# Split-precision projections, global and local attention, and a seven-product output projection

A Trainium2 kernel in Tile, and a series of changes to it. Each change is traced through the code, then its result is given.

`chunk1` projects the sample tokens, the first prompt columns and the meta tokens; `chunk2` projects the remaining prompt columns. `strips` streams weight strips in four chunks, splits each into a high and a low F32R part or reloads a low part stored earlier, and sums three TensorE products per contraction tile in PSUM. `attend` and its local variants form scores, subtract the maximum, exponentiate, multiply by the values, gate with `z` and store to the DRAM tiles `yd`; intermediate keys, values, queries and gates pass between the phases through other DRAM tiles. `outproj` multiplies `yd` by `w_out` in seven block products that are combined by sums, and works off the last local blocks among its first steps. Order comes from dependencies recorded as the code is traced, and from tagged pool slots that a later tile takes once every access to the earlier one is done.

## The inputs

The reference program's inputs, by name, type and shape:

~~~text
x_prompt: float32 [1, 1024, 2048]
x_sample: float32 [1, 256, 2048]
meta_tokens: float32 [16, 2048]
norm_w: float32 [1, 2048]
w_in: float32 [1, 2048, 6656]
q_norm_a: float32 [1, 128]
k_norm_a: float32 [1, 128]
q_norm_b: float32 [1, 128]
k_norm_b: float32 [1, 128]
rpb: float32 [1, 8, 15, 31]
w_out: float32 [1, 2048, 2048]
~~~

## The kernel

This version passes the check below. Parts that the changes do not touch are left out, as marked.

~~~python
from contextlib import ExitStack
import numpy as np
import concourse.bacc as bacc
import concourse.bass as bass
import concourse.bass_isa as bass_isa
import concourse.tile as tile
from concourse import mybir
from concourse.bass_utils import run_bass_kernel_spmd
from concourse.masks import make_identity
F32 = mybir.dt.float32
F32R = mybir.dt.float32r
AF = mybir.ActivationFunctionType
ALU = mybir.AluOpType
RED = bass_isa.ReduceOp
PSUM = bass.MemoryType.PSUM
DRAM = bass.MemoryType.DRAM
P = 128
DM = 2048
KT = 16
NMETA = 16
M3 = 3 * NMETA
ML = 4 * NMETA
NS = 256
NP = 1024
# ... lines 25 to 27 left out
NB = 512
NT2 = 272
NX = 560
ALIGN = 128
NH = 8
EPS = 1e-6
SCALE = 128 ** -0.5
NEG = -1e30
QB = 256
WIN0 = (0, 1, 3, 4)
HALF = 192
WTYPE = (0, 1, 1, 2)
FILL = 1
WCH = 4
LAG = 6
TH = (NP + NS) // 2
NT = TH // P
FB = 512
FH = DM // 2
QA, KA, VA, ZA, QB_, KB, VB, ZB = 0, 8, 10, 12, 20, 28, 36, 44
AGAIN = {KA, VA, ZA} | {a + h for a in (QB_, KB, VB, ZB) for h in range(4, 8)}
class Kern:
    def __init__(self, tc, io):
        self.tc, self.nc, self.io = tc, tc.nc, io
    def split(self, hi, lo, full):
        nc = self.nc
        self.hi = nc.scalar.copy(hi, full).ins
        return nc.vector.tensor_tensor(out=lo, in0=full, in1=hi.bitcast(F32), op=ALU.subtract).ins
    def rsqrt(self, ms, n):
        nc = self.nc
        l = self.ev.tile([P, n], F32, tag="ev", name="rs_l")
        nc.scalar.activation(l[:], ms, AF.Ln)
        r0 = self.ev.tile([P, n], F32, tag="ev", name="rs_r0")
# ... lines 61 to 65 left out
    def start_chunk(self, T):
        self.xs, self.xraw = {}, {}
        self.scale = self.rb, self.eb = [self.one.tile([P, T], F32, tag=n, name=n) for n in ("rb", "eb")]
    def load_x(self, kt):
        if kt < KT and kt not in self.xraw:
            r = self.xr.tile([P, T1], F32, tag="xr", name="xr")
            self.nc.sync.dma_start(r[:], self.io["x1"][:, kt, :])
            self.xraw[kt] = r[:]
# ... lines 74 to 80 left out
    def get_x(self, kt):
        nc = self.nc
        if kt not in self.xs:
# ... lines 84 to 86 left out
            t = self.x.tile([P, 2, T1], F32R, tag="x", name="x", align_bytes=ALIGN)
# ... lines 88 to 102 left out
    def load_x2(self, kt):
# ... lines 104 to 106 left out
        for i in range(2):
            r = self.xr.tile([P, T1], F32, tag="xr", name="xq")
# ... lines 109 to 123 left out
    def load_all_x(self):
        nc = self.nc
        for kt in range(KT):
            w = self.nw[:, kt:kt + 1]
            self.xs[kt] = []
            ta = self.x.tile([P, 2, NB], F32R, tag="xa", name="x", align_bytes=ALIGN)
            tb = self.xb.tile([P, NX], F32R, tag="xb", name="xb", align_bytes=ALIGN)
# ... lines 131 to 150 left out
    def strips(self, jobs, getx):
        nc, tc = self.nc, self.tc
        out = [[pool.tile([P, 512], F32, tag=tag, name="pp") for pool, tag in pools] for _, _, pools in jobs]
        for c in range(KT // WCH):
            ws = []
            for s, _, _ in jobs:
                with tc.high_priority(offset=self.woff):
                    w = self.raw.tile([P, WCH, P], F32, tag="raw", name="wr")
                    single = self.projected == 2 and c == 0 and not self.second
                    for i in range(0, WCH, 1 if single else WCH):
                        e = i + (1 if single else WCH)
                        self.lastw = nc.sync.dma_start(w[:, i:e], self.io["w_in"][s][:, c * WCH + i:c * WCH + e, :]).ins
                    wh = self.w.tile([P, WCH, P], F32R, tag="wh", name="wh")
                    wl = self.w.tile([P, WCH, P], F32R, tag="wl", name="wl")
                    if self.second and s not in AGAIN:
                        nc.sync.dma_start(wl[:].bitcast(F32), self.wld[s][:, c * WCH:(c + 1) * WCH, :])
                        nc.scalar.copy(wh[:], w[:])
                    else:
                        for i in range(0, WCH, 1 if single else WCH):
                            e = i + (1 if single else WCH)
                            self.lastsplit = self.split(wh[:, i:e], wl[:, i:e], w[:, i:e])
                            self.lasthi = self.hi
                ws.append((wh, wl))
                if not self.second and s not in AGAIN:
                    nc.sync.dma_start(self.wld[s][:, c * WCH:(c + 1) * WCH, :], wl[:].bitcast(F32))
            for b in range(len(jobs[0][1])):
                for k in range(WCH):
                    kt = c * WCH + k
                    xh, xl = getx(kt)[b]
                    first, last = kt == 0, kt == KT - 1
                    for (wh, wl), ps, (_, blocks, _) in zip(ws, out, jobs):
                        p, n = ps[b], blocks[b][1]
                        nc.tensor.matmul(p[:, :n], wh[:, k, :], xh[:, :n], start=first, stop=False)
                        nc.tensor.matmul(p[:, :n], wh[:, k, :], xl[:, :n], start=False, stop=False)
                        nc.tensor.matmul(p[:, :n], wl[:, k, :], xh[:, :n], start=False, stop=last)
        return out
    def qk_evac(self, ps, o, n, wc, rope, segs, full=None):
        nc = self.nc
        ms = self.ev.tile([P, n], F32, tag="ev", name="ms")
        nc.scalar.activation(ms[:], ps[:, :n], AF.Square, scale=P ** -0.5)
        m2 = self.ev.tile([P, n], F32, tag="ev", name="m2")
        nc.gpsimd.partition_all_reduce(m2[:], ms[:], P, RED.add)
        nc.vector.tensor_tensor(out=m2[:], in0=m2[:], in1=self.eb[:, o:o + n], op=ALU.add)
        if rope is not None:
            t = self.ev.tile([P, n], F32, tag="ev", name="t")
            nc.scalar.activation(t[:], ps[:, :n], AF.Copy, scale=wc)
            ts = self.ev.tile([P, n], F32, tag="ev", name="ts")
# ... lines 198 to 214 left out
    def v_rows(self, ps, o, n):
        vt = self.ev.tile([P, n], F32, tag="ev", name="vt")
        self.nc.vector.tensor_tensor(out=vt[:], in0=ps[:, :n], in1=self.rb[:, o:o + n], op=ALU.mult)
        return vt
    def v_turn(self, vt, offs, m=P):
        tp = self.tp.tile([P, 4, P], F32, tag="tp", name="tp")
        for i, o in enumerate(offs):
            self.nc.tensor.transpose(tp[:m, i, :], vt[:, o:o + m], self.ident[:])
        return tp[:m, :len(offs), :]
    def z_evac(self, ps, o, n, segs):
        nc = self.nc
        z = self.ev.tile([P, n], F32, tag="ev", name="z")
        nc.vector.tensor_tensor(out=z[:], in0=ps[:, :n], in1=self.rb[:, o:o + n], op=ALU.mult)
        a = self.ev.tile([P, n], F32, tag="ev", name="za")
# ... lines 229 to 235 left out
    def meta_scores(self, pm, meta, qh, ql, scale):
        nc = self.nc
        nc.tensor.matmul(pm[:ML + M3], meta, qh, start=True, stop=False)
        nc.tensor.matmul(pm[:ML + M3], meta, ql, start=False, stop=True)
        sm, sl = (self.sm.tile([M3, QB], F32, tag=n, name=n) for n in ("Sm", "Sl"))
        nc.scalar.activation(sl[:], pm[ML:ML + M3], AF.Copy, scale=scale)
        nc.vector.scalar_tensor_tensor(out=sm[:], in0=pm[:M3], scalar=scale, in1=sl[:], op0=ALU.mult, op1=ALU.add)
        return sm
    def all_max(self, m1, sm):
        nc = self.nc
        nc.vector.tensor_tensor(out=m1[:NMETA], in0=m1[:NMETA], in1=sm[:NMETA], op=ALU.max)
        ma = self.t.tile([P, QB], F32, tag="t", name="ma")
        nc.gpsimd.partition_all_reduce(ma[:], m1[:], P, RED.max)
        return ma
    def meta_probs(self, sm, ma, es):
        nc = self.nc
        nc.vector.tensor_tensor(out=sm[:], in0=sm[:], in1=ma[:M3], op=ALU.subtract)
        nc.scalar.activation(sm[:], sm[:], AF.Exp, scale=es)
        pm3 = self.pms[self.npm % 2]
        self.npm += 1
        nc.scalar.copy(pm3[:M3], sm[:])
        nc.vector.tensor_tensor(out=pm3[32:M3], in0=sm[32:M3], in1=pm3[32:M3].bitcast(F32), op=ALU.subtract)
        return pm3
    def all_sum(self, a1, sm):
        nc = self.nc
        nc.vector.tensor_tensor(out=a1[:NMETA], in0=a1[:NMETA], in1=sm[:NMETA], op=ALU.add)
        tot = self.t.tile([P, QB], F32, tag="t", name="tot")
        nc.gpsimd.partition_all_reduce(tot[:], a1[:], P, RED.add)
        return tot
    def put_y(self, po, tot, zs, ydst):
        nc = self.nc
        r = self.t.tile([P, QB], F32, tag="t", name="r")
        nc.scalar.activation(r[:], tot[:], AF.Ln)
        nc.scalar.activation(r[:], r[:], AF.Exp, scale=-1.0)
        nc.vector.tensor_tensor(out=tot[:], in0=tot[:], in1=r[:], op=ALU.mult)
        nc.vector.scalar_tensor_tensor(out=r[:], in0=tot[:], scalar=2.0, in1=r[:], op0=ALU.subtract, op1=ALU.mult)
        y = self.y.tile([P, QB], F32, tag="y", name="y")
        if len(zs.shape) == 3:
            nc.vector.tensor_tensor(out=y[:].rearrange("p (g r) -> p g r", g=4), in0=po[:].rearrange("p (g r) -> p g r", g=4),
                                    in1=zs, op=ALU.mult)
        else:
            nc.vector.tensor_tensor(out=y[:], in0=po[:], in1=zs, op=ALU.mult)
        nc.vector.scalar_tensor_tensor(out=y[:], in0=y[:], scalar=-1.0, in1=r[:], op0=ALU.mult, op1=ALU.mult)
        nc.sync.dma_start(ydst, y[:].rearrange("p (g r) -> p g r", g=ydst.shape[1]))
    def attend(self, q, zs, keys, meta, vals, vmeta, ydst):
        nc = self.nc
        nt = len(keys)
        qh, ql = q[:, 0, :], q[:, 1, :]
        S = []
        mx = None
        for p in range(nt // 2):
            ps = self.sp.tile([P, 2, QB], F32, tag="sp", name="sp")
            for i in range(2):
                kh, kl = keys[2 * p + i]
                nc.tensor.matmul(ps[:, i, :], kh, qh, start=True, stop=False)
                nc.tensor.matmul(ps[:, i, :], kh, ql, start=False, stop=False)
                nc.tensor.matmul(ps[:, i, :], kl, qh, start=False, stop=True)
            s = self.s.tile([P, 2, QB], F32, tag="S", name="S")
            nc.scalar.copy(s[:], ps[:])
            S.append(s)
            if p == 1:
                mx = self.mx.tile([P, 2, QB], F32, tag="mx", name="mx")
                nc.vector.tensor_tensor(out=mx[:], in0=S[0][:], in1=ps[:], op=ALU.max)
            elif p > 1:
                nc.vector.tensor_tensor(out=mx[:], in0=mx[:], in1=ps[:], op=ALU.max)
        pm = self.sp.tile([P, 2, QB], F32, tag="sp", name="sm_ps")
        sm = self.meta_scores(pm[:, 0, :], meta, qh, ql, 1.0)
        src = S[0] if mx is None else mx
        m1 = self.t.tile([P, QB], F32, tag="t", name="m1")
        nc.vector.tensor_tensor(out=m1[:], in0=src[:, 0, :], in1=src[:, 1, :], op=ALU.max)
        ma = self.all_max(m1, sm)
        mb = ma[:].unsqueeze(1).to_broadcast([P, 2, QB])
        for p in range(nt // 2):
            s = S[p][:]
            nc.vector.tensor_tensor(out=s, in0=s, in1=mb, op=ALU.subtract)
            nc.scalar.activation(s, s, AF.Exp, scale=SCALE)
            if p == 1:
                acc = self.mx.tile([P, 2, QB], F32, tag="mx", name="acc")
                nc.vector.tensor_tensor(out=acc[:], in0=S[0][:], in1=S[1][:], op=ALU.add)
            elif p > 1:
                nc.vector.tensor_tensor(out=acc[:], in0=acc[:], in1=s, op=ALU.add)
        pm3 = self.meta_probs(sm, ma, SCALE)
        src = S[0] if nt == 2 else acc
        a1 = self.t.tile([P, QB], F32, tag="t", name="a1")
        nc.vector.tensor_tensor(out=a1[:], in0=src[:, 0, :], in1=src[:, 1, :], op=ALU.add)
        tot = self.all_sum(a1, sm)
        po = self.op.tile([P, QB], F32, tag="po", name="po")
        for j in range(nt):
            p, i = divmod(j, 2)
            if i == 0:
                ph = self.ph.tile([P, 2, QB], F32R, tag="ph", name="ph", align_bytes=ALIGN)
                pl = self.ph.tile([P, 2, QB], F32R, tag="pl", name="pl", align_bytes=ALIGN)
                self.split(ph[:], pl[:], S[p][:])
            vh, vl = vals[j]
            nc.tensor.matmul(po[:], vh, ph[:, i, :], start=j == 0, stop=False)
            nc.tensor.matmul(po[:], vl, ph[:, i, :], start=False, stop=False)
            nc.tensor.matmul(po[:], vh, pl[:, i, :], start=False, stop=False)
        nc.tensor.matmul(po[:], vmeta, pm3[:], start=False, stop=True)
        self.put_y(po, tot, zs, ydst)
    def attend_sample(self, q, zs, k, km, vals, vmeta, tab, ydst):
        nc = self.nc
        ps = self.sp.tile([P, 2, QB], F32, tag="sp", name="sp")
# ... lines 338 to 340 left out
        pm = self.sp.tile([P, 2, QB], F32, tag="sp", name="sm_ps")
        nc.tensor.matmul(pm[:M3, 0, :], km, q, start=True, stop=True)
        sm = self.sm.tile([M3, QB], F32, tag="Sm", name="Sm")
        nc.scalar.activation(sm[:], pm[:M3, 0, :], AF.Copy, scale=SCALE)
        s = self.s.tile([P, 2, QB], F32, tag="S", name="S")
# ... lines 346 to 348 left out
        def ap(t, off, dims):
            return bass.AP(t.tensor, t.offset + off, [list(t.ap[0])] + dims)
        def gather(name, op):
            m = self.t.tile([P, QB], F32, tag="t", name=name)
            nc.vector.tensor_copy(ap(m[:], 0, [[192, 2], [1, 64]]), ap(s, 0, [[320, 2], [1, 64]]))
            nc.vector.tensor_tensor(out=m[:, 64:192], in0=s[:, 64:192], in1=s[:, 192:320], op=op)
            return m
# ... lines 356 to 361 left out
        po = self.op.tile([P, QB], F32, tag="po", name="po")
# ... lines 363 to 366 left out
    def attend_strip(self, q, qf, zs, k, meta, vals, vmeta, tab, w, ydst):
# ... lines 368 to 371 left out
        pa = self.sp.tile([P, 2, QB], F32, tag="sp", name="sp")
        pb = self.sp.tile([P, 2, QB], F32, tag="sp", name="sp")
        sa = self.s.tile([P, 2, QB], F32, tag="S", name="S")
        sb = self.s.tile([P, 2, QB], F32, tag="S", name="S")
        pa, pb, sa, sb = (x[:].rearrange("p a b -> p (a b)") for x in (pa, pb, sa, sb))
        def part(a, b, t):
            return (a[:, :P], b[:, :192], b[:, 192:384], a[:, P:2 * P])[t]
# ... lines 379 to 389 left out
        def ap(t, off, dims):
            return bass.AP(t.tensor, t.offset + off, [list(t.ap[0])] + dims)
        def gather(name, op):
            m = self.t.tile([P, QB], F32, tag="t", name=name)
# ... lines 394 to 406 left out
        po = self.op.tile([P, QB], F32, tag="po", name="po")
# ... lines 408 to 412 left out
    def bias_table(self, h, name, shape):
        tab = self.tab.tile([P, *shape], F32, tag="bt", name=name)
        with self.tc.issue_after(self.lastw):
            self.nc.sync.dma_start(tab[:], self.io[name][h])
        return tab
    def rows_out(self, vt, n, dst, o):
        nc = self.nc
        for a in range(0, n, 4 * P):
            offs = range(a, min(n, a + 4 * P), P)
            full = [x for x in offs if x + P <= n]
            t = self.ev.tile([P, 4, P], F32, tag="ev", name="vl")
            tp = self.tp.tile([P, 4, P], F32, tag="tp", name="tp")
# ... lines 425 to 430 left out
            if f < len(offs):
                m = n - offs[f]
                t = self.ev.tile([m, P], F32, tag="ev", name="vl")
                nc.scalar.copy(t[:], tp[:m, f, :])
                nc.sync.dma_start(dst[o + n - m:o + n], t[:])
    def copy_km(self, k):
        km = self.k.tile([P, 8, NMETA], F32R, tag="km", name="km")[:, :7]
        for i, c, n in ((0, 0, 4), (1, 4, 3)):
            self.nc.scalar.copy(km[:, c:c + n], k[:, i, :].bitcast(F32).unsqueeze(1).to_broadcast([P, n, NMETA]))
        return km.rearrange("p c m -> p (c m)")
    def load_vm(self, g):
        self.nc.sync.dma_start(self.vm3[:M3].bitcast(F32), self.vmd[g][:])
        return self.vm3
    def meta_tiles(self):
        self.npm = 0
        self.pms = [self.mt.tile([P, QB], F32R, tag=f"Pm{i}", name="Pm") for i in range(2)]
        self.vm3 = self.mt.tile([P, P], F32R, tag="vm", name="vm3")
        for t in (*self.pms, self.vm3):
            self.nc.gpsimd.memset(t[:].bitcast(F32), 0.0)
# ... lines 450 to 465 left out
    def w_sums(self):
        nc, w = self.nc, self.io["w_out"]
        def sub(out, a, b):
            nc.vector.tensor_tensor(out=out, in0=a, in1=b, op=ALU.subtract)
        for k in range(8):
            for o in range(0, FH, FB):
                q = {}
                for n, j, c in (("12", k, FH + o), ("11", k, o), ("22", 8 + k, FH + o), ("21", 8 + k, o)):
                    r = self.xr.tile([P, FB], F32, tag="xr", name="wq")
                    nc.sync.dma_start(r[:], w[:, j, c:c + FB])
                    q[n] = r[:]
                yield
                with self.tc.issue_after(self.lastsplit):
                    sub(q["11"], q["12"], q["11"])
                    sub(q["12"], q["22"], q["12"])
                    sub(q["22"], q["22"], q["11"])
                    sub(q["21"], q["22"], q["21"])
                for n, p in (("11", 5), ("12", 7), ("22", 6), ("21", 4)):
                    nc.sync.dma_start(self.td[p][:, k, o:o + FB], q[n])
                yield
    def chunk1(self):
        nc, io = self.nc, self.io
        self.woff, self.second, self.projected, self.sums = 0, False, 0, self.w_sums()
        self.scale2 = [self.one2.tile([P, T2], F32, tag=n, name=n) for n in ("rb2", "eb2")]
        self.xsq = {}
        self.start_chunk(T1)
        nc.sync.dma_start(self.nw[:], io["norm_w"])
        self.load_x(0)
        rope = self.tab.tile([P, 2, T1], F32, tag="bt", name="rope")
        ct, st = rope[:, 0, :], rope[:, 1, :]
        B0, BQ = (0, T1), (0, NS + C1P)
        PM = NS + C1P
        def kb_strip(s, g, wc):
            kf = self.k.tile([P, T1], F32, tag="k1", name="kcf")
            def evac(ps):
                self.qk_evac(ps[0], 0, T1, wc, None, [], kf[:])
                nc.sync.dma_start(self.kfd[g][:], kf[:, NS:])
                km = self.k.tile([P, 8, NMETA], F32, tag="km", name="kmf")[:, :3]
                nc.scalar.copy(km, kf[:, PM:].unsqueeze(1).to_broadcast([P, 3, NMETA]))
                return kf, km.rearrange("p c m -> p (c m)")
            return s, [B0], evac
        def qb_strip(s, h, wc):
            q = self.s.tile([P, 2, QB], F32, tag="S", name="qs")
            q = q[:].rearrange("p a b -> p (a b)")
            def evac(ps):
                o, n = BQ
                self.qk_evac(ps[0], o, n, wc, None, [], q[:, :n])
                nc.sync.dma_start(self.qfd[h][:], q[:, NS:n])
                return q[:, :NS]
            return s, [BQ], evac
        def k_strip(s, g, wc, rope):
            kt_ = self.k.tile([P, 2, T1], F32R, tag="k1", name="kc1")
            def evac(ps):
                self.qk_evac(ps[0], 0, T1, wc, (ct, st) if rope else None, [(0, T1, kt_[:, 0, :], kt_[:, 1, :])])
                nc.sync.dma_start(self.kd[g][:], kt_[:, :, NS:].bitcast(F32))
                return kt_, self.copy_km(kt_[:, :, PM:])
            return s, [B0], evac
        def v_strip(s, g):
            loc = g > 1
            vs = self.v.tile([P, 2 if loc else 4, P], F32 if loc else F32R, tag="v0", name="vs")
            vm = self.v.tile([NMETA, 2, P], F32R, tag="vm1", name="vm")
            def evac(ps):
                vt = self.v_rows(ps[0], *B0)
                self.split(vm[:, 0:1, :], vm[:, 1:2, :], self.v_turn(vt, [PM], NMETA))
                if loc:
                    nc.scalar.copy(vs[:], self.v_turn(vt, [0, P]))
                else:
                    self.split(vs[:, :2, :], vs[:, 2:, :], self.v_turn(vt, [0, P]))
                self.rows_out(vt[:, NS:PM], C1P, self.vn[g], 0)
                for i, j in enumerate((0, 1, 0)):
                    nc.sync.dma_start(self.vmd[g][NMETA * i:NMETA * (i + 1)], vm[:, j, :].bitcast(F32))
                return vs, self.load_vm(g)
            return s, [B0], evac
        def q_strip(s, h, wc, rope):
            q = self.s.tile([P, 2, QB], F32R, tag="S", name="qs")
            def evac(ps):
                o, n = BQ
                qp = [self.ev.tile([P, C1P], F32R, tag="ev", name="qp") for _ in range(2)]
                self.qk_evac(ps[0], o, n, wc, (ct[:, o:o + n], st[:, o:o + n]) if rope else None,
                             [(0, NS, q[:, 0, :], q[:, 1, :]), (NS, C1P, qp[0][:], qp[1][:])])
                for i in range(2):
                    nc.sync.dma_start(self.qd[h][:, i, :], qp[i][:].bitcast(F32))
                return q
            return s, [BQ], evac
        def z_strip(s, h):
            z = self.mx.tile([P, QB], F32, tag="mx", name="zs")
            def evac(ps):
                zp = self.ev.tile([P, C1P], F32, tag="ev", name="zp")
                self.z_evac(ps[0], *BQ, [(0, NS, z[:]), (NS, C1P, zp[:])])
                nc.sync.dma_start(self.zd[h][:, :C1P], zp[:])
                return z
            return s, [BQ], evac
        def run(h, q, z, k, v, vm, tab):
            k, km = k
            ydst = self.yd[h // 8][:, NP // P:, h % 8, :]
            if tab is not None:
                self.attend_sample(q, z[:], k, km, v, vm[:], tab, ydst)
                return
            keys = [(k[:, 0, P * j:P * j + P], k[:, 1, P * j:P * j + P]) for j in range(2)]
            self.attend(q, z[:], keys, km, [(v[:, j, :], v[:, 2 + j, :]) for j in range(2)], vm[:], ydst)
        pr = self.project
        kw, qw, kwb, qwb = (self.nqkw[:, i:i + 1] for i in (1, 0, 3, 2))
        for g in range(2):
            if g == 0:
                self.consts = [(self.qkw[:], io["qkw"]), (ct, io["ropec"][:, :T1]), (st, io["ropes"][:, :T1])]
                k, (v, vm) = pr(k_strip(KA, 0, kw, True), v_strip(VA, 0))
                self.woff = 300
            else:
                k, = pr(k_strip(KA + g, g, kw, True))
                (v, vm), = pr(v_strip(VA + g, g))
            for h in range(4 * g, 4 * g + 4):
                z, = pr(z_strip(ZA + h, h))
                q, = pr(q_strip(QA + h, h, qw, True))
                run(h, q, z, k, v, vm, None)
        for h in range(8):
            kj, qj = kb_strip(KB + h, 2 + h, kwb), qb_strip(QB_ + h, 8 + h, qwb)
            k, = pr(kj)
            q, = pr(qj)
            vj, zj = v_strip(VB + h, 2 + h), z_strip(ZB + h, 8 + h)
            if h < 7:
                (v, vm), = pr(vj)
                z, = pr(zj)
            else:
                (v, vm), z = pr(vj, zj)
            run(8 + h, q, z, k, v, vm, self.bias_table(h, "bs", (2 * HALF,))[:])
    def chunk2(self):
        nc, io = self.nc, self.io
        self.second = True
        self.xs = {}
        self.rb, self.eb = self.scale2
        rope = self.tab.tile([P, 2, T2], F32, tag="bt", name="rope2")
# ... lines 597 to 599 left out
        BL = [(0, NB), (NB, T2 - NB)]
        def k_first(g):
            t = self.k.tile([P, 2 * NP + 2 * NMETA], F32R, tag="k1", name="kf", align_bytes=ALIGN)
            k, m = (x.rearrange("p (i n) -> p i n", i=2) for x in (t[:, :2 * NP], t[:, 2 * NP:]))
            nc.sync.dma_start(k[:, :, :C1P].bitcast(F32), self.kd[g][:, :, :C1P])
            nc.sync.dma_start(m.bitcast(F32), self.kd[g][:, :, C1P:])
            return k, self.copy_km(m)
        def k_strip(s, g, wc, rope):
            k, km = k_first(g)
            def evac(ps):
                for p, (o, n) in zip(ps, BL):
                    rp = (ct[:, o:o + n], st[:, o:o + n]) if rope else None
                    self.qk_evac(p, o, n, wc, rp, [(0, n, k[:, 0, C1P + o:C1P + o + n], k[:, 1, C1P + o:C1P + o + n])])
                return k, km
            return s, BL, evac
        def v_rows_of(s, g):
            def evac(ps):
                for p, (o, n) in zip(ps, BL):
                    self.rows_out(self.v_rows(p, o, n), n, self.vn[g], C1P + o)
            return s, BL, evac
        def v_tiles(g):
            h, l = (self.v.tile([P, 8, P], F32R, tag=f"v{i}", name="va", align_bytes=ALIGN) for i in range(2))
            nc.sync.dma_start(l[:].bitcast(F32), self.vn[g][:].rearrange("(t p) d -> p t d", p=P))
            nc.scalar.copy(h[:], l[:].bitcast(F32))
            nc.vector.tensor_tensor(out=l[:], in0=l[:].bitcast(F32), in1=h[:].bitcast(F32), op=ALU.subtract)
            return [(h[:, j, :], l[:, j, :]) for j in range(8)], self.load_vm(g)
        def v_windows(h):
            v = []
            for i in range(2):
                t = self.v.tile([P, 8, P], F32, tag=f"v{i}", name="vw", align_bytes=ALIGN)
# ... lines 630 to 634 left out
        def q_strip(s, h, wc, rope):
            q = self.q.tile([P, 2, NP], F32R, tag="q", name="q", align_bytes=ALIGN)
            nc.sync.dma_start(q[:, :, :C1P].bitcast(F32), self.qd[h][:])
            def evac(ps):
                for p, (o, n) in zip(ps, BL):
                    rp = (ct[:, o:o + n], st[:, o:o + n]) if rope else None
                    self.qk_evac(p, o, n, wc, rp, [(0, n, q[:, 0, C1P + o:C1P + o + n], q[:, 1, C1P + o:C1P + o + n])])
                return q
            return s, BL, evac
        def z_strip(s, h):
            z = self.z.tile([P, NP], F32, tag="z", name="z")
            nc.sync.dma_start(z[:, :C1P], self.zd[h][:, :C1P])
            def evac(ps):
                for p, (o, n) in zip(ps, BL):
                    self.z_evac(p, o, n, [(0, n, z[:, C1P + o:C1P + o + n])])
                return z
            return s, BL, evac
        def qk_late(s, wc, dst):
            def evac(ps):
                for p, (o, n) in zip(ps, BL):
                    self.qk_evac(p, o, n, wc, None, [(0, n, dst[:, o:o + n], None)])
            return s, BL, evac
        def z_late(s, dst):
            def evac(ps):
                for p, (o, n) in zip(ps, BL):
                    zt = self.ev.tile([P, n], F32, tag="ev", name="zt")
                    self.z_evac(p, o, n, [(0, n, zt[:])])
                    nc.sync.dma_start(dst[:, C1P + o:C1P + o + n], zt[:])
            return s, BL, evac
        def k_load(g):
            k = self.k.tile([P, NP + NMETA], F32, tag="k1", name="kfull", align_bytes=ALIGN)
# ... lines 666 to 668 left out
            km = self.k.tile([P, 8, NMETA], F32R, tag="km", name="km")[:, :7]
# ... lines 670 to 673 left out
        def q_load(h):
            qf = self.qf.tile([P, NP], F32, tag="qf", name="qfull")
            nc.sync.dma_start(qf[:, :C1P], self.qfd[h][:])
            nc.sync.dma_start(qf[:, C1P:], self.q2d[h][:])
            q = self.q.tile([P, 2, NP], F32R, tag="q", name="q", align_bytes=ALIGN)
            self.split(q[:, 0, :], q[:, 1, :], qf[:])
            return q, qf
        def z_load(h):
            z = self.z.tile([P, NP], F32, tag="z", name="z")
            nc.sync.dma_start(z[:], self.zd[h][:])
            return z
        def strips_of(t):
            return t.rearrange("p (g r) -> p g r", g=4)
        def run_block(h, b, q, z, k, v, tab):
            k, km = k
            v, vm = v
# ... lines 690 to 696 left out
            keys = [(k[:, 0, o:o + P], k[:, 1, o:o + P]) for o in range(0, NP, P)]
            self.attend(q[:, :, c], z[:, c], keys, km, v, vm[:], self.yd[0][:, 2 * b:2 * b + 2, h, :])
        def run(h, q, z, k, v, tab):
            for b in range(4):
                run_block(h, b, q, z, k, v, tab)
        def local_blocks():
            def load(h):
                k, v = k_load(2 + h), v_windows(h)
                tab, q, z = self.bias_table(h, "bt", (3, 384)), q_load(8 + h), z_load(8 + h)
                return q, z, k, v, tab
            tiles = load(0)
            for h in range(NH):
                for b in range(4):
                    run_block(8 + h, b, *tiles)
                    if b == 3 and h + 1 < NH:
                        tiles = load(h + 1)
                    yield
        pr = self.project
        kw, qw, kwb, qwb = (self.nqkw[:, i:i + 1] for i in (1, 0, 3, 2))
        late = []
        for h in range(NH):
            late += [v_rows_of(VB + h, 2 + h), qk_late(KB + h, kwb, self.k2d[2 + h]), qk_late(QB_ + h, qwb, self.q2d[8 + h]),
                     z_late(ZB + h, self.zd[8 + h])]
        def fill(n):
            for _ in range(min(n, len(late))):
                pr(late.pop(0))
        for g in range(2):
            if g == 0:
                k, _ = pr(k_strip(KA, 0, kw, True), v_rows_of(VA, 0))
            else:
                k, = pr(k_strip(KA + g, g, kw, True))
                pr(v_rows_of(VA + g, g))
            v = v_tiles(g)
            for h in range(4 * g, 4 * g + 4):
                z, = pr(z_strip(ZA + h, h) + (((self.sp, "sp"),) if h == 0 else ()))
                q, = pr(q_strip(QA + h, h, qw, True))
                run(h, q, z, k, v, None)
                fill(FILL)
        self.blocks = local_blocks()
        n, done = len(late), 0
        for i in range(n):
            fill(1)
            while done < 4 * (NH - 1) and done * n < 4 * (NH - 1) * (i + 1):
                next(self.blocks)
                done += 1
    def in_order(self, traced):
        cur = self.nc.cur_bb.bb.instructions
        last = {}
        for n, i in enumerate(cur):
            if n >= traced and i.engine in last:
                self.tc.add_manual_dep(i, last[i.engine], mybir.DependencyInfo(
                    mybir.DependencyClass.NoSync, mybir.DependencyReason.DATA), reason="in_order")
            last[i.engine] = i.name
        return len(cur)
    def y_load(self, p, t):
        def half(i, h):
            r = self.yr.tile([P, 8, P], F32, tag="yr", name="yr")
            self.nc.sync.dma_start(r[:], self.yd[i][:, NT * h + t])
            return r[:]
        if p in (1, 2):
            los = [self.w.tile([P, WCH, P], F32R, tag="wl", name="yl") for _ in range(2)]
            for i, l in enumerate(los):
                self.lasty = self.nc.sync.dma_start(l[:].bitcast(F32), self.yd[p - 1][:, t, WCH * i:WCH * i + WCH]).ins
            return los
        return [half(*x) for x in {7: [(0, 0), (0, 1)], 5: [(0, 1), (1, 1)], 6: [(0, 0)], 3: [(1, 0)], 4: [(1, 1)]}[p]]
    def y_operand(self, p, t, r):
        nc = self.nc
        if p in (1, 2):
            his, los, full = [], r, [l[:].bitcast(F32) for l in r]
            for l, f in zip(los, full):
                his.append(self.w.tile([P, WCH, P], F32R, tag="wh", name="yh"))
# ... lines 768 to 779 left out
        for i in range(2):
            his.append(self.w.tile([P, WCH, P], F32R, tag="wh", name="yh"))
            los.append(self.w.tile([P, WCH, P], F32R, tag="wl", name="yl"))
            self.split(his[i][:], los[i][:], v[:, WCH * i:WCH * i + WCH])
        return his, los
    def w_load(self, p, j):
        b, k = divmod(j, 8)
        src = {1: (0, 0), 2: (8, 0), 3: (8, FH)}.get(p)
        r = self.xb.tile([P, FB], F32, tag="xb", name="ww", align_bytes=ALIGN)[:]
# ... lines 789 to 793 left out
    def w_operand(self, r):
        w = self.x.tile([P, 2, FB], F32R, tag="xa", name="wm", align_bytes=ALIGN)
        self.split(w[:, 0, :], w[:, 1, :], r)
        return w
    def x_load(self, p, t, b):
        if p not in (2, 7, 3, 4):
            return None
        o = self.ob.tile([P, FB], F32, tag="o", name="o")
        c, h = {2: (0, 0), 7: (1, 1), 3: (1, 0), 4: (0, 1)}[p]
        self.nc.sync.dma_start(o[:], self.io["xr"][:, NT * h + t, FH * c + FB * b:][:, :FB])
        return o
    def products(self, ws, y):
        nc = self.nc
        ps = self.pq.tile([P, FB], F32, tag="pq", name="pq")
        for k in range(8):
            wh, wl = ws[k][:, 0, :], ws[k][:, 1, :]
            yh, yl = (a[k // WCH][:, k % WCH, :] for a in y)
            nc.tensor.matmul(ps[:], yh, wh, start=k == 0, stop=False)
            nc.tensor.matmul(ps[:], yh, wl, start=False, stop=False)
            nc.tensor.matmul(ps[:], yl, wh, start=False, stop=k == 7)
        return ps[:]
    def out_sums(self, p, i, ps, o):
        nc = self.nc
        def add(out, a, b, op=ALU.add):
            nc.vector.tensor_tensor(out=out, in0=a, in1=b, op=op)
        if p == 1:
            self.U[i] = (self.us if i < 8 else self.raw).tile([P, FB], F32, tag="u" if i < 8 else "raw", name="u")
            nc.scalar.copy(self.U[i][:], ps)
            return None
        if p == 5:
            self.V[i] = self.vs.tile([P, FB], F32, tag="v", name="v")
            nc.scalar.copy(self.V[i][:], ps)
            return None
        u = self.U[i][:]
        if p == 6:
            add(u, ps, u)
            add(self.V[i][:], self.V[i][:], u)
            return None
        if p in (2, 4):
            add(o[:], o[:], u)
            add(o[:], o[:], ps, ALU.add if p == 2 else ALU.subtract)
            return o
        add(o[:], o[:], self.V[i][:])
        add(o[:], ps, o[:])
        if p == 7:
            add(u, ps, u)
        return o
    def store(self, o, p, t, b):
        c, h = {2: (0, 0), 7: (1, 1), 3: (1, 0), 4: (0, 1)}[p]
        self.nc.sync.dma_start(self.io["y"][:, NT * h + t, FH * c + FB * b:][:, :FB], o[:])
    def outproj(self, end_attention):
        self.U, self.V = {}, {}
        order = (1, 2, 5, 6, 7, 3, 4)
        N = 2 * NT * len(order)
        def step(n):
            q, r = divmod(n, 2 * NT)
            return order[q], *divmod(r, 2)
        def tile_of(m):
            return order[m // NT], m % NT
        M = NT * len(order)
        yr, ys, wr, ws, x, out = {}, {}, {}, {}, {}, {}
        def load_y(m):
            if m < M and m not in yr:
                yr[m] = self.y_load(*tile_of(m))
        def make_y(m):
            if m < M:
                load_y(m)
                ys[m] = self.y_operand(*tile_of(m), yr.pop(m))
        def load_w(q, j):
            if q < len(order):
                wr[q, j] = self.w_load(order[q], j)
        def make_w(q, j):
            if q < len(order):
                ws[q, j] = self.w_operand(wr.pop((q, j)))
# ... lines 868 to 876 left out
        for n in range(N):
# ... lines 878 to 892 left out
            if q:
                for i in (n, n + 1, n + 2):
                    if i < N and i not in x:
                        x[i] = self.x_load(*step(i))
            direct = m + 1 < 2 * NT
            if direct:
                (load_y, make_y)[b](m + 1)
            elif m + 2 < M:
                load_y(m + 2)
            if b == 0 and not direct:
                make_y(m + 1)
            ps = self.products([ws[q, 8 * b + k] for k in range(8)], ys[m])
# ... lines 905 to 907 left out
            o = self.out_sums(p, 2 * t + b, ps, x.pop(n, None))
            if o:
                out[n] = o
            if 2 < n < 2 * NT:
                next(self.blocks, None)
            if traced:
                traced = self.in_order(traced)
        for n in sorted(out):
            self.store(out[n], *step(n))
    def build(self):
# ... lines 918 to 920 left out
        with tc.tile_pool(name="dr", bufs=1, space=DRAM) as dp, tc.tile_pool(name="const", bufs=1) as cp, \
                tc.tile_pool(name="raw", bufs=3) as self.raw, tc.tile_pool(name="w", bufs=4) as self.w:
            self.kd = [dp.tile([P, 2, NMETA + C1P], F32, name=f"kd{g}") for g in range(2)]
            self.kfd = [dp.tile([P, NMETA + C1P], F32, name=f"kfd{g}") for g in range(10)]
            self.vn = [dp.tile([NP, P], F32, name=f"vn{g}") for g in range(10)]
            self.vmd = [dp.tile([M3, P], F32, name=f"vmd{g}") for g in range(10)]
            self.qd = [dp.tile([P, 2, C1P], F32, name=f"qd{h}") for h in range(8)]
            self.qfd = [dp.tile([P, C1P], F32, name=f"qfd{h}") for h in range(16)]
            self.zd = [dp.tile([P, NP], F32, name=f"zd{h}") for h in range(16)]
            self.k2d = [dp.tile([P, T2], F32, name=f"k2d{g}") for g in range(10)]
            self.q2d = [dp.tile([P, T2], F32, name=f"q2d{h}") for h in range(16)]
            self.yd = [dp.tile([P, 2 * NT, 8, P], F32, name=f"yd{i}") for i in range(2)]
            self.x2d = [dp.tile([P, T2], F32, name=f"x2d{k}") for k in range(KT)]
            self.wld = [dp.tile([P, KT, P], F32, name=f"wld{c}") for c in range(52)]
            self.td = {p: dp.tile([P, 8, FH], F32, name=f"td{p}") for p in (5, 6, 7, 4)}
            self.ident = cp.tile([P, P], F32, name="ident")
            make_identity(nc, self.ident)
            self.nw = cp.tile([P, KT], F32, name="nw")
            self.nqkw = cp.tile([P, 4], F32, name="nqkw")
            self.qkw = cp.tile([P, 4], F32, name="qkw")
            with ExitStack() as ps, ExitStack() as es_y:
                def pool(stack, name, bufs, **kw):
                    setattr(self, name, stack.enter_context(tc.tile_pool(name=name, bufs=bufs, **kw)))
                for name, bufs in (("sp", 2), ("op", 1), ("tp", 1)):
                    pool(ps, name, bufs, space=PSUM)
                es_pp, es_one, es_x, es_attn, es_proj, es_late = (ExitStack() for _ in range(6))
                kw = {"reuse_waits": "tile"}
                pool(ps, "pad", 1, side="right")
                self.pad.tile([P, 24], F32, name="pad")
# ... lines 950 to 952 left out
                self.meta_tiles()
                work = (("s", 5), ("ph", 2), ("sm", 2), ("mx", 2), ("t", 6))
                raw = self.raw
                with ExitStack() as es_1:
                    pool(es_1, "x", 16, side="right")
                    for name, bufs in (("raw", 5), ("tab", 1), ("k", 1), ("v", 1), *work, ("y", 2), ("one", 1), ("ev", 9), ("xr", 10)):
                        pool(es_1, name, bufs)
                    self.chunk1()
                self.raw = raw
                pool(es_x, "x", 16, side="right", **kw)
                pool(es_x, "xb", 16, side="right", **kw)
                pool(es_proj, "ev", 8, side="right", **kw)
                for name, bufs in (("k", 1), ("v", 1), ("tab", 1), ("q", 1), ("z", 1), *work, ("y", 1), ("qf", 1)):
                    pool(es_attn, name, bufs, **kw)
                self.chunk2()
                es_proj.close()
                es_pp.close()
                pool(es_y, "pq", 4, space=PSUM, **kw)
                pool(es_late, "us", 8, side="right", **kw)
                def end_attention():
                    es_attn.close()
                    for name, bufs in (("yr", 4), ("ysp", 1), ("vs", 2 * NT), ("ob", 5)):
                        pool(es_y, name, bufs, **kw)
                    self.ysum = [self.ysp.tile([P, 8, P], F32, tag=f"ys{k}", name="ysum") for k in range(NT)]
                self.outproj(end_attention)
# ... lines 978 to 980 left out
def _grid(rows):
    g, c, r, b = np.meshgrid(np.arange(rows // 4), np.arange(8), np.arange(4), np.arange(8), indexing="ij")
    r, c = (4 * g + r).reshape(-1), (8 * c + b).reshape(-1)
    return r * 64 + c, r, c
# ... lines 985 to 1014 left out
def _lay(x):
    return np.ascontiguousarray(x.reshape(x.shape[0], KT, P).transpose(2, 1, 0))
def _strips(w):
    n = w.shape[1] // P
    return np.ascontiguousarray(w.reshape(KT, P, n, P).transpose(2, 1, 0, 3))
def _rows(a):
    return np.ascontiguousarray(a.reshape(-1, P, a.shape[1]).transpose(1, 0, 2))
def kernel(x_prompt, x_sample, meta_tokens, norm_w, w_in, q_norm_a, k_norm_a, q_norm_b, k_norm_b, rpb, w_out):
# ... lines 1023 to 1038 left out
    io = {k: nc.dram_tensor(f"in_{k}", v.shape, mybir.dt.from_np(v.dtype), kind="ExternalInput").ap() for k, v in ins.items()}
    io.update({k: nc.dram_tensor(f"out_{k}", s, F32, kind="ExternalOutput").ap() for k, s in outs.items()})
# ... lines 1041 to 1048 left out
~~~

## The check

Each version is built for the chip and then run in the instruction-level simulator with its race detector on. The run must end, and the outputs must be finite and agree with the reference within bounds. A version can fail by a data race (a PSUM bank conflict among them), a semaphore race, a deadlock, NaN or inf, wrong values, a read of memory that it has not written, or a refusal by the build. The simulator fills memory that was never written with NaN and refuses most reads of bytes that still belong to an earlier tile. Tile gives a tile its slot at its first write; tiles of one tag take their slots in the order in which the code first writes them, while other ready work may be reordered; a deadlock over slots is found when the kernel is built.

## Change 1, to the kernel above

~~~diff
--- before.py
+++ after.py
@@ -237,7 +237,8 @@
         nc = self.nc
         nc.tensor.matmul(pm[:ML + M3], meta, qh, start=True, stop=False)
         nc.tensor.matmul(pm[:ML + M3], meta, ql, start=False, stop=True)
-        sm, sl = (self.sm.tile([M3, QB], F32, tag=n, name=n) for n in ("Sm", "Sl"))
+        sm = self.sm.tile([M3, QB], F32, tag="Sm", name="Sm")
+        sl = self.t.tile([P, QB], F32, tag="t", name="Sl")[:M3]
         nc.scalar.activation(sl[:], pm[ML:ML + M3], AF.Copy, scale=scale)
         nc.vector.scalar_tensor_tensor(out=sm[:], in0=pm[:M3], scalar=scale, in1=sl[:], op0=ALU.mult, op1=ALU.add)
         return sm
@@ -256,10 +257,11 @@
         nc.scalar.copy(pm3[:M3], sm[:])
         nc.vector.tensor_tensor(out=pm3[32:M3], in0=sm[32:M3], in1=pm3[32:M3].bitcast(F32), op=ALU.subtract)
         return pm3
-    def all_sum(self, a1, sm):
+    def all_sum(self, a1, sm, tot=None):
         nc = self.nc
         nc.vector.tensor_tensor(out=a1[:NMETA], in0=a1[:NMETA], in1=sm[:NMETA], op=ALU.add)
-        tot = self.t.tile([P, QB], F32, tag="t", name="tot")
+        if tot is None:
+            tot = self.t.tile([P, QB], F32, tag="t", name="tot")
         nc.gpsimd.partition_all_reduce(tot[:], a1[:], P, RED.add)
         return tot
     def put_y(self, po, tot, zs, ydst):
@@ -276,7 +278,7 @@
         else:
             nc.vector.tensor_tensor(out=y[:], in0=po[:], in1=zs, op=ALU.mult)
         nc.vector.scalar_tensor_tensor(out=y[:], in0=y[:], scalar=-1.0, in1=r[:], op0=ALU.mult, op1=ALU.mult)
-        nc.sync.dma_start(ydst, y[:].rearrange("p (g r) -> p g r", g=ydst.shape[1]))
+        self.ystore = nc.sync.dma_start(ydst, y[:].rearrange("p (g r) -> p g r", g=ydst.shape[1])).ins
     def attend(self, q, zs, keys, meta, vals, vmeta, ydst):
         nc = self.nc
         nt = len(keys)
@@ -319,6 +321,7 @@
         a1 = self.t.tile([P, QB], F32, tag="t", name="a1")
         nc.vector.tensor_tensor(out=a1[:], in0=src[:, 0, :], in1=src[:, 1, :], op=ALU.add)
         tot = self.all_sum(a1, sm)
+        yield
         po = self.op.tile([P, QB], F32, tag="po", name="po")
         for j in range(nt):
             p, i = divmod(j, 2)
~~~

This change moves `Sl` from the `sm` pool to tag `t`, gives `all_sum` an optional `tot`, records the output store as `self.ystore`, and puts a `yield` in `attend` after `tot`. Two things are to be checked: whether the six `t` slots cover `Sl` together with `m1`, `ma`, `a1`, `tot` and `r`, and whether every caller of `attend` runs its body through `put_y`.

`meta_scores` draws `Sl` first, and one pass through `attend` then draws `m1`, `ma`, `a1`, `tot` and `r`: six tiles on the six slots of `t`. The last reader of `Sl` is the `scalar_tensor_tensor` that writes `sm`, ahead of `m1`, so the seventh tile, the next block's `Sl`, finds a slot without readers. No printed call passes `tot` to `all_sum`, so that tile is drawn as before. For `attend` the slots suffice.

The `yield` makes `attend` a generator function: calling it runs no line of its body. `run` in `chunk1` calls `self.attend(q, z[:], keys, km, ...)` as a plain statement, and `run_block` ends with the same kind of call. Both drop the returned object, so no score, no `po` and no `put_y` is traced for heads 0 to 7.

Those calls are the printed writers of `self.yd[0]`: row tiles 8 and 9 from `chunk1`, 0 to 7 from `chunk2`. `order` begins with product 1, whose `y_load` copies `self.yd[p - 1][:, t, ...]`, that is `yd[0]`, into a `wl` tile. No byte there was ever written, so the load brings in NaN.

Verdict: it produces NaN or inf.

Result: the version produced NaN or inf.

~~~text
NonfiniteError: yd0_165 has 65536 nan elements, 100%
~~~

## Change 2, to the kernel above

This one passes the check and is taken as given; a later change starts from it.

~~~diff
--- before.py
+++ after.py
@@ -810,7 +810,7 @@
             yh, yl = (a[k // WCH][:, k % WCH, :] for a in y)
             nc.tensor.matmul(ps[:], yh, wh, start=k == 0, stop=False)
             nc.tensor.matmul(ps[:], yh, wl, start=False, stop=False)
-            nc.tensor.matmul(ps[:], yl, wh, start=False, stop=k == 7)
+            self.lastmm = nc.tensor.matmul(ps[:], yl, wh, start=False, stop=k == 7).ins
         return ps[:]
     def out_sums(self, p, i, ps, o):
         nc = self.nc
~~~

## Change 3, to the kernel above

This one passes the check and is taken as given; a later change starts from it.

~~~diff
--- before.py
+++ after.py
@@ -955,7 +955,7 @@
                 raw = self.raw
                 with ExitStack() as es_1:
                     pool(es_1, "x", 16, side="right")
-                    for name, bufs in (("raw", 5), ("tab", 1), ("k", 1), ("v", 1), *work, ("y", 2), ("one", 1), ("ev", 9), ("xr", 10)):
+                    for name, bufs in (("raw", 5), ("tab", 1), ("k", 1), ("v", 1), *work, ("y", 2), ("one", 1), ("ev", 9), ("xr", 10), ("w1", 2)):
                         pool(es_1, name, bufs)
                     self.chunk1()
                 self.raw = raw
~~~

## Change 4, on top of change 3

~~~diff
--- before.py
+++ after.py
@@ -9,6 +9,7 @@
 from concourse.masks import make_identity
 F32 = mybir.dt.float32
 F32R = mybir.dt.float32r
+BF16 = mybir.dt.bfloat16
 AF = mybir.ActivationFunctionType
 ALU = mybir.AluOpType
 RED = bass_isa.ReduceOp
@@ -36,6 +37,7 @@
 QB = 256
 WIN0 = (0, 1, 3, 4)
 HALF = 192
+WARM = 9
 WTYPE = (0, 1, 1, 2)
 FILL = 1
 WCH = 4
@@ -153,21 +155,20 @@
         out = [[pool.tile([P, 512], F32, tag=tag, name="pp") for pool, tag in pools] for _, _, pools in jobs]
         for c in range(KT // WCH):
             ws = []
-            for s, _, _ in jobs:
+            for j, (s, _, _) in enumerate(jobs):
+                wp = self.w if j < 2 else self.w1
                 with tc.high_priority(offset=self.woff):
                     w = self.raw.tile([P, WCH, P], F32, tag="raw", name="wr")
-                    single = self.projected == 2 and c == 0 and not self.second
-                    for i in range(0, WCH, 1 if single else WCH):
-                        e = i + (1 if single else WCH)
+                    cuts = ((0, 1), (1, WCH)) if self.projected == 3 and c == 0 and not self.second else ((0, WCH),)
+                    for i, e in cuts:
                         self.lastw = nc.sync.dma_start(w[:, i:e], self.io["w_in"][s][:, c * WCH + i:c * WCH + e, :]).ins
-                    wh = self.w.tile([P, WCH, P], F32R, tag="wh", name="wh")
-                    wl = self.w.tile([P, WCH, P], F32R, tag="wl", name="wl")
+                    wh = wp.tile([P, WCH, P], F32R, tag="wh", name="wh")
+                    wl = wp.tile([P, WCH, P], F32R, tag="wl", name="wl")
                     if self.second and s not in AGAIN:
                         nc.sync.dma_start(wl[:].bitcast(F32), self.wld[s][:, c * WCH:(c + 1) * WCH, :])
                         nc.scalar.copy(wh[:], w[:])
                     else:
-                        for i in range(0, WCH, 1 if single else WCH):
-                            e = i + (1 if single else WCH)
+                        for i, e in cuts:
                             self.lastsplit = self.split(wh[:, i:e], wl[:, i:e], w[:, i:e])
                             self.lasthi = self.hi
                 ws.append((wh, wl))
@@ -491,6 +492,11 @@
         self.start_chunk(T1)
         nc.sync.dma_start(self.nw[:], io["norm_w"])
         self.load_x(0)
+        wz = self.ev.tile([P, 2 * QB], BF16, tag="ev", name="wz")
+        nc.vector.memset(wz[:], 0.0)
+        warm = self.sp.tile([P, 2, QB], F32, tag="sp", name="warm")
+        for _ in range(WARM):
+            nc.tensor.matmul(warm[:].rearrange("p a b -> p (a b)"), wz[:, :P], wz[:], start=True, stop=True)
         rope = self.tab.tile([P, 2, T1], F32, tag="bt", name="rope")
         ct, st = rope[:, 0, :], rope[:, 1, :]
         B0, BQ = (0, T1), (0, NS + C1P)
@@ -568,25 +574,27 @@
         for g in range(2):
             if g == 0:
                 self.consts = [(self.qkw[:], io["qkw"]), (ct, io["ropec"][:, :T1]), (st, io["ropes"][:, :T1])]
-                k, (v, vm) = pr(k_strip(KA, 0, kw, True), v_strip(VA, 0))
+                k, (v, vm), z = pr(k_strip(KA, 0, kw, True), v_strip(VA, 0), z_strip(ZA, 0))
                 self.woff = 300
             else:
                 k, = pr(k_strip(KA + g, g, kw, True))
                 (v, vm), = pr(v_strip(VA + g, g))
             for h in range(4 * g, 4 * g + 4):
-                z, = pr(z_strip(ZA + h, h))
+                if h:
+                    z, = pr(z_strip(ZA + h, h))
                 q, = pr(q_strip(QA + h, h, qw, True))
                 run(h, q, z, k, v, vm, None)
         for h in range(8):
             kj, qj = kb_strip(KB + h, 2 + h, kwb), qb_strip(QB_ + h, 8 + h, qwb)
             k, = pr(kj)
-            q, = pr(qj)
             vj, zj = v_strip(VB + h, 2 + h), z_strip(ZB + h, 8 + h)
             if h < 7:
+                q, = pr(qj)
                 (v, vm), = pr(vj)
-                z, = pr(zj)
             else:
-                (v, vm), z = pr(vj, zj)
+                (v, vm), = pr(vj)
+                q, = pr(qj)
+            z, = pr(zj)
             run(8 + h, q, z, k, v, vm, self.bias_table(h, "bs", (2 * HALF,))[:])
     def chunk2(self):
         nc, io = self.nc, self.io
~~~

This change adds `WARM` bf16 matmuls on zeros, projects `z_strip(ZA, 0)` with the first two strips using weights from `w1`, recuts the early weight loads, and reorders the last local head. Two things are to be checked: whether three jobs in `strips` can hold their `wh`, `wl` and PSUM tiles together, and whether `warm` and `wz` release their `sp` and `ev` slots to later tiles.

Each chunk of `strips` takes one `wh` and one `wl` per job. Jobs 0 and 1 share four slots a tag in `self.w`, job 2 has two in `self.w1`, so two chunks fit at once, and chunk c+2 waits for these slots only on the splits and matmuls of chunk c, which need nothing later. `chunk2` never passes a third job, so `w1` is not touched after `es_1` closes. In PSUM the three jobs have one block each. `sp`, `op` and `tp` take four of eight banks, and `chunk2`'s joint call through `project` keeps 2 x 2 = 4 accumulators open throughout; three are fewer. `cuts` covers 0 to `WCH` in both forms.

`wz` is written by one memset and read by nine matmuls. `warm` is one bank, written by those matmuls and read by nothing. Both slots come free after the ninth, which waits only for the memset and the eight before it.

Head 0 takes `z` from the joint call and `if h:` skips only that strip. In the last local head `q` (`S`) and `v` (`v0`, `vm1`) use different result tags, and `run` follows both, so the exchange alters no value.

Verdict: it passes the check.

Result: the version passed the check.

## Change 5, on top of change 2

~~~diff
--- before.py
+++ after.py
@@ -736,9 +736,10 @@
         n, done = len(late), 0
         for i in range(n):
             fill(1)
-            while done < 4 * (NH - 1) and done * n < 4 * (NH - 1) * (i + 1):
+            while done < 4 * (NH - 1) and done * n < 4 * (NH - 1) * (i + 1 + max(0, i + 5 - n) / 3):
                 next(self.blocks)
                 done += 1
+        next(self.blocks)
     def in_order(self, traced):
         cur = self.nc.cur_bb.bb.instructions
         last = {}
@@ -908,8 +909,9 @@
             o = self.out_sums(p, 2 * t + b, ps, x.pop(n, None))
             if o:
                 out[n] = o
-            if 2 < n < 2 * NT:
-                next(self.blocks, None)
+            if n < 2 * NT:
+                with self.tc.issue_after(self.lastmm):
+                    next(self.blocks, None)
             if traced:
                 traced = self.in_order(traced)
         for n in sorted(out):
~~~

This change advances `self.blocks` faster near the end of `chunk2`, takes one more block there, and in `outproj` issues blocks behind `self.lastmm` from the first step. Two things are to be checked: whether `fill` has traced every write of `vn`, `k2d`, `q2d` and `zd` for a head before `load` reads them, and whether the `issue_after` edges leave an order that the slots allow.

`late` has 32 entries; the eight `fill(FILL)` calls take eight, so `n` is 24 and head 7's four entries are popped at `i` = 20 to 23, `z_late(ZB + h, self.zd[8 + h])` last. `load(7)` runs inside the 28th `next`, after block 3 of head 6. The new bound `28 * (i + 1 + max(0, i + 5 - n) / 3) / 24` is 24.9 at `i` = 20, 26.4 at 21 and 28 at 22, so `done` reaches 25, 27 and 28. `load(7)` is therefore traced at `i` = 22: the value, key and query entries are in, the gate entry is not.

`z_load(15)` reads all of `self.zd[15][:]`, where `chunk1` wrote only `[:, :C1P]`. A write traced later cannot precede this read, so every column from `C1P` on arrives as NaN.

The edges are not at fault. `products` sets `self.lastmm` earlier in the same step, and each edge runs from it to TensorE instructions traced later, the direction of the code's own slot order. Of 32 blocks, 28 + 1 are taken in `chunk2` and three at `n` = 0 to 2. The missing columns decide.

Verdict: it produces NaN or inf.

Result: the version produced NaN or inf.

~~~text
NonfiniteError: zd15_138 has 100352 nan elements, 76.5625%
~~~

## Change 6, on top of change 4

~~~diff
--- before.py
+++ after.py
@@ -580,8 +580,7 @@
                 k, = pr(k_strip(KA + g, g, kw, True))
                 (v, vm), = pr(v_strip(VA + g, g))
             for h in range(4 * g, 4 * g + 4):
-                if h:
-                    z, = pr(z_strip(ZA + h, h))
+                z, = pr(z_strip(ZA + h, h))
                 q, = pr(q_strip(QA + h, h, qw, True))
                 run(h, q, z, k, v, vm, None)
         for h in range(8):
~~~

This change drops the `if h:` guard, so `z_strip(ZA, 0)` is projected again for head 0 after the joint first projection. Two things are to be checked: whether the two `mx` slots can serve both `zs` tiles of head 0 and those after them, and whether the second write of `zd[0]` is ordered after the first and leaves the same values.

`z_strip` draws one `zs` from the two `mx` slots. The joint call's `z` is rebound before `run` reads it, so its slot needs only its evacuation to finish. The second `zs` of head 0 takes the other slot and is the one `attend` reads; head 1's takes the first, which waits for no attention block. `attend` has two key tiles here, `nt // 2` is 1, and neither `mx` nor `acc` is drawn. Head 2's tile waits for head 0's `put_y`, already traced. The two slots suffice.

Both evacuations store to `self.zd[0][:, :C1P]`. `zd` comes from the DRAM pool `dp`, so the second write to the same bytes is ordered after the first by dependency tracking. The values agree: strip 12, the same `BQ` columns, `kt` rising from 0 to 15 with the products `wh`·`xh`, `wh`·`xl`, `wl`·`xh` into its own accumulator, then `rb`. Cutting the split in two changes no element. Strip 12 is in `AGAIN`, so `wld` is written neither time. `chunk2` reads `zd[0]` after both stores, and the repeat costs only time.

Verdict: it passes the check.

Result: the version passed the check.
